# A change to a kernel

A Trainium2 kernel in Tile for eight cores. Each change is traced through the code before it is run; then its result is given, and at the end why.

## The inputs

From the reference program:

~~~python
D_MODEL = 1024
BATCH = 1
SEQ = 2048
DEPTH = 1
GRID_W = 64
CTX_LEN = 256
FOURIER_WIDTH = D_MODEL // 4
FOURIER_GROUPS = 4
FOURIER_GROUP_DIM = FOURIER_WIDTH // FOURIER_GROUPS
RET_WIDTH = D_MODEL - FOURIER_WIDTH
RET_HEADS = 6
RET_V_DIM = RET_WIDTH // RET_HEADS
RET_QK_DIM = RET_V_DIM // 2
RET_QK_WIDTH = RET_HEADS * RET_QK_DIM
RET_CHUNK = 128
ROPE_BASE = 10000.0
D_FF = -(-8 * D_MODEL // (3 * 256)) * 256
PROJ_WIDTH = FOURIER_WIDTH + 2 * RET_QK_WIDTH + 2 * RET_WIDTH
LN_EPS = 1e-6
DEEPNORM_ALPHA = (2.0 * DEPTH) ** 0.25
DEEPNORM_BETA = (8.0 * DEPTH) ** -0.25
kernel_name = "hymba_fnet_retnet_deepnorm_dit"
F32 = jnp.float32
_first_inputs = setup_float32
_narrow_inputs = setup_float32
~~~

The reference program's inputs, by name, type and shape, before any split over the cores:

~~~text
x: bfloat16 [1, 2048, 1024]
c: bfloat16 [1, 1024]
ctx: bfloat16 [1, 256, 1024]
c_ctx: bfloat16 [1024]
w_mod: bfloat16 [1, 1024, 6144]
b_mod: bfloat16 [1, 6144]
w_in: bfloat16 [1, 1024, 2560]
w_out: bfloat16 [1, 1024, 1024]
decay_fwd: bfloat16 [1, 6]
decay_bwd: bfloat16 [1, 6]
ln1_g: bfloat16 [1, 1024]
ln1_b: bfloat16 [1, 1024]
w_ffn_gate: bfloat16 [1, 1024, 2816]
w_ffn_up: bfloat16 [1, 1024, 2816]
w_ffn_down: bfloat16 [1, 2816, 1024]
ln2_g: bfloat16 [1, 1024]
ln2_b: bfloat16 [1, 1024]
~~~

## The kernel

This version passes the check below. Parts that the changes do not touch are left out, as marked.

~~~python
import numpy as np
import ml_dtypes
from contextlib import ExitStack
import concourse.bass as bass
import concourse.tile as tile
from concourse import mybir
from concourse.libnrt import PhysicalAddress, get_dma_mask_from_physical, logical_to_physical_core_id
BF = mybir.dt.bfloat16
F32 = mybir.dt.float32
ACTF = mybir.ActivationFunctionType
ALU = mybir.AluOpType
ALPHA = 2.0 ** 0.25
EPS = 1e-6
GROUPS = [list(range(8))]
NB = ml_dtypes.bfloat16
def input_shard_spec():
    return {"x": (None, ("core_a", "core_b", "hbm"), None)}
def _tables():
    N = 2048
    n = np.arange(1024)
    dft = np.zeros((8, 8, 128, 512), np.float64)
    for i in range(8):
# ... lines 23 to 65 left out
    ident = np.eye(128)
    return (dft.astype(NB), cb.astype(NB), rope.astype(NB).reshape(8, 128, 512), small.astype(NB), ident.astype(NB))
def kernel(tc, ins, outs):
# ... lines 69 to 71 left out
    dft_d = nc.inline_tensor(dft_np, name="dft_tab")
# ... lines 73 to 79 left out
    V, A, G, T, S = nc.vector, nc.scalar, nc.gpsimd, nc.tensor, nc.sync
    E = mybir.EngineType
    IO = dict(allow_small_or_imprecise_dtypes=True)
    with ExitStack() as es:
        P = es.enter_context(tc.sbuf_pool(name="persist", bufs=1))
        PS = es.enter_context(tc.psum_pool(name="ps", bufs=1))
        W2 = es.enter_context(tc.sbuf_pool(name="ffnw", bufs=1))
        es.enter_context(tc.manual_schedule(engines={E.PE, E.DVE, E.Activation, E.Pool, E.SP}))
        def ps(tag, shape=(128, 512), dt=F32):
            return PS.tile(list(shape), dt, name=tag, tag=tag, bufs=4 if tag == "y" else 2)
        ident = P.tile([128, 128], BF, name="ident")
        ident32 = P.tile([16, 16], F32, name="ident32")
        x_sb = [P.tile([128, 1024], BF, name=f"x{t}") for t in range(2)]
        mixT = P.tile([128, 8, 256], BF, name="mixT")
        modT = P.tile([128, 16, 2], F32, name="modT")
        mod2T = P.tile([128, 16], F32, name="mod2T")
        gt2b = P.tile([128, 1024], BF, name="gt2b")
        x1 = [P.tile([128, 1024], BF, name=f"x1_{t}") for t in range(2)]
        u2T = P.tile([128, 8, 256], BF, name="u2T")
        eps_t = P.tile([128, 1], F32, name="eps")
        eps_a = P.tile([128, 1], F32, name="epsa")
        mhalf = P.tile([128, 6], F32, name="mhalf")
        sel = P.tile([8, 4, 128], BF, name="sel")
        gtb = P.tile([8, 512], BF, name="gtb")
        mall2 = P.tile([8, 512], F32, name="mall2")
        ph1 = ExitStack()
        Bp = ph1.enter_context(tc.sbuf_pool(name="phB", bufs=1))
        phA = ExitStack()
        Q = phA.enter_context(tc.sbuf_pool(name="phA", bufs=1))
        ctx_sb = [Q.tile([128, 1024], BF, name=f"ctx{t}") for t in range(2)]
        hat_ = Q.tile([128, 2, 1024], BF, name="hatx", tag="hat", bufs=1)
        hat = [hat_[:, t, :] for t in range(2)]
        wctx = Q.tile([128, 8, 288], BF, name="wctx")
        c_sb = Q.tile([16, 128], BF, name="c_sb")
        zeros = mixT[:, 0:2, :].rearrange("p a b -> p (a b)")
        ones = P.tile([1, 32], BF, name="ones")
        wm1 = Q.tile([128, 8, 256], BF, name="wm1", tag="w256", bufs=3)
        bm1 = Q.tile([1, 256], BF, name="bm1")
        rope = Q.tile([128, 2, 2, 2, 64], BF, name="rope")
        small = Bp.tile([128, 126], BF, name="small")
        lgin = Bp.tile([128, 12], BF, name="lgin")
        bm2 = Q.tile([1, 512], BF, name="bm2")
        cbt = Bp.tile([128, 2, 128], BF, name="cbt")
        msg = Bp.tile([128, 1376], BF, name="msg")
        recv = Bp.tile([128, 8, 1376], BF, name="recv")
# ... lines 125 to 129 left out
        A.dma_start(out=c_sb[0:8, :], in_=ins["c"][0].rearrange("(k p) -> k p", p=128))
        A.dma_start(out=c_sb[8:16, :], in_=ins["c_ctx"][:].rearrange("(k p) -> k p", p=128))
        A.dma_start(out=ident[:], in_=ident_d[:, :])
        S.dma_start(out=x_sb[0][:], in_=x_d[0:128, :])
        S.dma_start(out=x_sb[1][:], in_=x_d[128:256, :])
        A.preload_act_table_set("natural_log_exp_and_others")
        pid = nc.sync.partition_id()
        pidg = nc.gpsimd.partition_id()
        S.dma_start(out=wm1[:], in_=wm_v[:, :, bass.ds(pid * 256, 256)])
        S.dma_start(out=bm1[:], in_=ins["b_mod"][:, bass.ds(pid * 256, 256)])
        S.dma_start(out=ident32[:], in_=ident32_d[:, :])
        sc_sb = Bp.tile([128, 8, 32], BF, name="sc_sb")
        mrow = Q.tile([128, 64], F32, name="mrow")
# ... lines 143 to 149 left out
        def warm(tag, n, cols=512):
            p_ = ps(tag)
            for _ in range(n):
                T.matmul(p_[:, 0:cols], lhsT=zeros[:, 0:128], rhs=zeros[:, 0:cols], start=True, stop=True)
        def load_w(name, c0, n):
            t_ = Q.tile([128, 8, n], BF, name=name, tag="w256" if n == 256 else "wp", bufs=3 if n == 256 else 2)
            S.dma_start(out=t_[:], in_=w_in_v[:, :, c0:c0 + n])
            return t_
        def load_w768(t_, c0, i):
            S.dma_start(out=t_[:, :, i * 384:(i + 1) * 384], in_=w_in_v[:, :, c0 + i * 384:c0 + (i + 1) * 384])
            return t_[:, :, i * 384:(i + 1) * 384]
        wk = load_w("wk", 640, 384)
        S.dma_start(out=lgin[:, 0:6], in_=ins["decay_fwd"][:, :].to_broadcast([128, 6]))
        S.dma_start(out=lgin[:, 6:12], in_=ins["decay_bwd"][:, :].to_broadcast([128, 6]))
        S.dma_start(out=small[:], in_=small_d[bass.ds(pid, 1)].rearrange("o p c -> (o p) c"))
        S.dma_start(out=rope[:].rearrange("p a b c d -> p (a b c d)"),
                    in_=rope_d[bass.ds(pid, 1)].rearrange("o p c -> (o p) c"))
        zpos = Bp.tile([128, 2, 2], F32, name="zpos")
        G.iota(zpos[:, 0, :], [[-128, 2]], base=255, channel_multiplier=-1, **IO)
        G.iota(zpos[:, 1, :], [[128, 2]], base=0, channel_multiplier=1, **IO)
        ex = Q.tile([128, 256], F32, name="ex")
        G.iota(ex[0:64, :], [[1, 256]], base=1, channel_multiplier=0, **IO)
        G.iota(ex[64:128, :], [[-1, 256]], base=256, channel_multiplier=0, **IO)
        rel = Q.tile([128, 3, 128], F32, name="rel")
        G.iota(rel[:, 0:2, :], [[128, 2], [1, 128]], base=0, channel_multiplier=-1, **IO)
        G.iota(rel[:, 2, :], [[-1, 128]], base=128, channel_multiplier=1, **IO)
        relA = Q.tile([128, 128], F32, name="relA")
        relB = Q.tile([128, 128], F32, name="relB")
        G.tensor_scalar(out=relA[:], in0=rel[:, 0, :], scalar1=0.0, scalar2=None, op0=ALU.max)
        G.tensor_scalar(out=relB[:], in0=rel[:, 0, :], scalar1=-1.0, scalar2=0.0, op0=ALU.mult, op1=ALU.max)
        def stats(st, hh, src):
            V.bn_stats(out=st[:, hh, :], in_=src)
        def new_st(tag, n=2):
            st = P.tile([128, n, 6], F32, name="st" + tag, tag=f"st{n}", bufs=4)
            mv = P.tile([128, 2], F32, name="mv" + tag, tag="mv", bufs=4)
            rs = P.tile([128, 1], F32, name="rs" + tag, tag="rs", bufs=4)
            return st, mv, rs
        def aggr_ln(st, mv, rs, eps=None):
            V.bn_aggr(out=mv[:], in_=st[:].rearrange("p a b -> p (a b)"))
            A.activation(out=rs[:], in_=mv[:, 1:2], func=ACTF.Ln, bias=(eps_t if eps is None else eps)[:])
            A.activation(out=rs[:], in_=rs[:], func=ACTF.Exp, scale=-0.5)
        def aggr_pow(st, mv, rs, eps):
            V.bn_aggr(out=mv[:], in_=st[:].rearrange("p a b -> p (a b)"))
            V.tensor_scalar_add(rs[:], mv[:, 1:2], eps)
            G.tensor_tensor(out=rs[:], in0=rs[:], in1=mhalf[:, 0:1], op=ALU.pow)
        def normalize(dst, src, mv, rs):
            V.tensor_scalar(out=dst, in0=src, scalar1=mv[:, 0:1], scalar2=rs[:], op0=ALU.subtract, op1=ALU.mult)
        def halves(tl):
            return tl[:, 0:512], tl[:, 512:1024]
        e_sb = Q.tile([128, 2, 8], F32, name="e_sb")
        mall = Q.tile([16, 256], F32, name="mall")
        trp = {}
        def transposes(nm, src, t):
            for half in range(2):
                if t == 0:
                    trp[nm, half] = ps("y", (128, 4, 256), BF)
                for k in range(4):
                    T.transpose(trp[nm, half][:, k, t * 128:(t + 1) * 128],
                                src[:, (half * 4 + k) * 128:(half * 4 + k + 1) * 128], ident[:])
        def modulate(nm, dst, ci):
            for kk in range(8):
                src = trp[nm, kk // 4][:, kk % 4, :]
                if kk >= 4:
                    A.activation(out=dst[:, kk, :], in_=src, func=ACTF.Identity,
                                 bias=modT[:, kk, ci:ci + 1], scale=modT[:, 8 + kk, ci:ci + 1])
                else:
                    V.tensor_scalar(out=dst[:, kk, :], in0=src, scalar1=modT[:, 8 + kk, ci:ci + 1],
                                    scalar2=modT[:, kk, ci:ci + 1], op0=ALU.mult, op1=ALU.add)
        lg = Bp.tile([128, 12], F32, name="lg")
        lt1 = Bp.tile([128, 12], F32, name="lt1")
        lgp = Bp.tile([128, 6], F32, name="lgp")
        lgs = Bp.tile([128, 6], F32, name="lgs")
        zt = Bp.tile([128, 2, 2, 6], F32, name="zt")
        wcmb = Bp.tile([128, 9, 6], F32, name="wcmb")
        xiT = Bp.tile([128, 6, 256], BF, name="xiT")
        D = Bp.tile([128, 6, 2, 256], BF, name="Dmask")
        diag = Bp.tile([128, 54, 64], BF, name="diag")
        dup = Bp.tile([128, 2, 64], BF, name="dup")
        def mask_off(h):
            A.activation(out=D[:, h, 0, 128:256], in_=rel[:, 1, :], func=ACTF.Exp, scale=lg[:, h:h + 1])
            A.activation(out=D[:, h, 1, 0:128], in_=rel[:, 2, :], func=ACTF.Exp, scale=lg[:, 6 + h:7 + h])
        def mask_diag(h, n):
            A.activation(out=D[:, h:h + n, 0, 0:128], in_=tm[:, h:h + n, :], func=ACTF.Exp)
        def xi_head(h):
            A.activation(out=xiT[:, h, :], in_=ex[:], func=ACTF.Exp, scale=lgp[:, h:h + 1])
        def diags(s0, s1):
            n = (s1 - s0) * 6
            G.tensor_tensor(out=diag[:, s0 * 6:s1 * 6, :], in0=dup[:, 0, :].unsqueeze(1).to_broadcast([128, n, 64]),
                            in1=wcmb[:, s0:s1, :].rearrange("p s h -> p (s h)").unsqueeze(2).to_broadcast([128, n, 64]), op=ALU.mult)
        with tc.collective(replica_groups=GROUPS, shared_outs=[mall[:]], sems=1) as cc:
            warm("y", 7)
# ... lines 241 to 253 left out
            stats(st1[0], 1, x_sb[1][:, 512:1024])
            def gemv(p_, n, w, bias):
                for k in range(8):
                    for j in range(4):
                        T.matmul(p_[32 * j:32 * j + 32, 0:n], lhsT=sc_sb[:, k, :], rhs=w(k, j), start=k == 0, stop=False)
                for j in range(4):
                    T.matmul(p_[32 * j:32 * j + 32, 0:n], lhsT=ones[:], rhs=bias[:, j * n:(j + 1) * n], start=False, stop=True)
            def bcast(dst, src, rows, n, sem):
                inc = 0
                for j in range(4):
                    inc += cc.remote_dma_broadcast_einops(dst[:, j * n:(j + 1) * n], src[32 * j:32 * j + rows, :],
                                                          remote_sem=sem, repeat="R p f -> S (R p) f")
                cc.wait_inc(sem, inc, acquire=[dst[:]])
            pm = ps("a")
            gemv(pm, 64, lambda k, j: wm1[:, k, 64 * j:64 * j + 64], bm1)
# ... lines 269 to 275 left out
            wvt = Bp.tile([128, 8, 768], BF, name="wvt", tag="wv", bufs=1)
# ... lines 277 to 284 left out
        for i in range(2):
            t_ = Q.tile([128, 8, 256], BF, name=f"wm2_{i}", tag="w256", bufs=3)
            S.dma_start(out=t_[:], in_=wm_v[:, :, bass.ds(pid * 512 + 2048 + 256 * i, 256)])
            wm2.append(t_)
        S.dma_start(out=bm2[:], in_=ins["b_mod"][:, bass.ds(pid * 512 + 2048, 512)])
        wgt_ = Bp.tile([128, 8, 768], BF, name="wgt", tag="wv", bufs=1)
        wgt = []
        def big(name, shape):
            return W2.tile(shape, BF, name=name, tag="fw", bufs=4)
        tm = W2.tile([128, 16, 128], F32, name="dtmp", tag="fw", bufs=4)
        dft = big("dft", [128, 8, 512])
# ... lines 296 to 301 left out
        V.tensor_copy(out=modT[:, 0:8, :].rearrange("p (r j) c -> p j r c", j=2), in_=pmt[:, :, 0:4, :])
        V.tensor_scalar_add(modT[:, 8:16, :].rearrange("p (r j) c -> p j r c", j=2), pmt[:, :, 4:8, :], 1.0)
        uT = Bp.tile([128, 8, 256], BF, name="uT")
# ... lines 305 to 307 left out
        V.tensor_scalar(out=lt1[:], in0=lgin[:], scalar1=-1.0, scalar2=None, op0=ALU.mult)
        V.tensor_tensor(out=lt1[:], in0=lgin[:], in1=lt1[:], op=ALU.min)
        A.activation(out=lt1[:], in_=lt1[:], func=ACTF.Exp)
        A.activation(out=lt1[:], in_=lt1[:], func=ACTF.Ln, bias=1.0)
        V.tensor_scalar(out=lg[:], in0=lgin[:], scalar1=0.0, scalar2=None, op0=ALU.min)
        V.tensor_tensor(out=lg[:], in0=lg[:], in1=lt1[:], op=ALU.subtract)
        V.tensor_copy(out=lgp[0:64, :], in_=lg[0:64, 0:6])
        V.tensor_copy(out=lgp[64:128, :], in_=lg[64:128, 6:12])
        for q in range(2):
            for hf in range(2):
                sl = slice(64 * hf, 64 * hf + 64)
                V.tensor_copy(out=lgs[sl, q::2], in_=lg[sl, 6 * (q ^ hf) + q:6 * (q ^ hf) + 6:2])
        V.tensor_tensor(out=wcmb[:], in0=lgs[:].unsqueeze(1).to_broadcast([128, 9, 6]),
                        in1=small[:, 0:54].rearrange("p (s h) -> p s h", s=9), op=ALU.mult)
        A.activation(out=wcmb[:], in_=wcmb[:], func=ACTF.Exp)
        V.tensor_tensor(out=wcmb[:], in0=wcmb[:], in1=small[:, 54:108].rearrange("p (s h) -> p s h", s=9), op=ALU.mult)
# ... lines 324 to 327 left out
        A.activation(out=zt[:], in_=zt[:], func=ACTF.Exp)
        def proj_mm(wt, ts, n, tag="a"):
            p_ = [ps(tag) for _ in ts]
            for k in range(8):
                for i, t in enumerate(ts):
                    T.matmul(p_[i][:, 0:n], lhsT=uT[:, k, t * 128:(t + 1) * 128], rhs=wt[:, k, :], start=k == 0, stop=k == 7)
            return p_
        def rope_raw(psrc, nm):
            raw = Q.tile([128, 384], BF, name="raw" + nm, tag="raw", bufs=2)
            A.copy(out=raw[:], in_=psrc[:, 0:384])
            return raw
        def do_rope(raw, t, qk, nm):
            t1 = Q.tile([128, 6, 64], BF, name="rt1" + nm, tag="rt1", bufs=2)
            t2 = Q.tile([128, 6, 2, 2, 16], BF, name="rt2" + nm, tag="rt2", bufs=2)
            r = Bp.tile([128, 6, 64], BF, name="r" + nm)
            raw3 = raw[:].rearrange("p (h e) -> p h e", h=6)
            V.tensor_tensor(out=t1[:], in0=raw3, in1=rope[:, t, qk, 0, :].unsqueeze(1).to_broadcast([128, 6, 64]), op=ALU.mult)
            raw5 = raw[:].rearrange("p (h a b e) -> p h a b e", h=6, a=2, b=2)
            sn = rope[:, t, qk, 1, :].rearrange("p (a b e) -> p a b e", a=2, b=2)
            for b in range(2):
                V.tensor_tensor(out=t2[:, :, :, b, :], in0=raw5[:, :, :, 1 - b, :],
                                in1=sn[:, :, b, :].unsqueeze(1).to_broadcast([128, 6, 2, 16]), op=ALU.mult)
            V.tensor_tensor(out=r[:].rearrange("p h e -> p (h e)"), in0=t1[:].rearrange("p h e -> p (h e)"),
                            in1=t2[:].rearrange("p h a b e -> p (h a b e)"), op=ALU.add)
            return r
        k_r, kz = [], []
        def k_scaled(t):
            z_ = Bp.tile([128, 6, 2, 64], BF, name=f"kz{t}")
            for d in range(2):
                G.tensor_tensor(out=z_[:, :, d, :], in0=k_r[t][:],
                                in1=zt[:, d, t, :].unsqueeze(2).to_broadcast([128, 6, 64]), op=ALU.mult)
            kz.append(z_)
        qkT = Bp.tile([128, 2, 3, 256], BF, name="qkT")
        def qk_transpose(i, src, tag="b"):
            pt = ps(tag, (128, 4, 256), BF)
            for pr in range(3):
                for t in range(2):
                    T.transpose(pt[:, pr, t * 128:(t + 1) * 128],
                                src[t][:, 2 * pr:2 * pr + 2, :].rearrange("p h e -> p (h e)"), ident[:])
            A.copy(out=qkT[:, i], in_=pt[:, 0:3, :])
        sg = [Bp.tile([128, 768], BF, name=f"sg{t}") for t in range(2)]
        eg = Bp.tile([128, 768], F32, name="eg")
        sgm = Bp.tile([128, 768], BF, name="sgm")
        cst = Bp.tile([128, 8, 96], BF, name="cst")
        def gate_proj(i, t):
            p_, = proj_mm(wgt[i], (t,), 384, "a" if t == 0 or i == 1 else "b")
            A.copy(out=sg[t][:, i * 384:(i + 1) * 384], in_=p_[:, 0:384])
            A.activation(out=eg[:, i * 384:(i + 1) * 384], in_=p_[:, 0:384], func=ACTF.Exp, scale=-1.0)
        def gate_sig(c0, cw):
            A.activation(out=eg[:, c0:c0 + cw], in_=eg[:, c0:c0 + cw], func=ACTF.Ln, bias=1.0)
            A.activation(out=sgm[:, c0:c0 + cw], in_=eg[:, c0:c0 + cw], func=ACTF.Exp, scale=-1.0)
        v_sb = [Bp.tile([128, 768], BF, name=f"v{t}") for t in range(2)]
        cst_ = [new_st("c0"), new_st("c1")]
        def ctx_stats(t):
            stats(cst_[t][0], 0, ctx_sb[t][:, 0:512])
            stats(cst_[t][0], 1, ctx_sb[t][:, 512:1024])
            aggr_ln(*cst_[t])
        def v_proj(i, t):
            p_, = proj_mm(wv[i], (t,), 384, "b")
            A.copy(out=v_sb[t][:, i * 384:(i + 1) * 384], in_=p_[:, 0:384])
        def f_proj(t):
            p_, = proj_mm(wf, (t,), 256, "b")
            A.copy(out=msg[:, 864 + 256 * t:1120 + 256 * t], in_=p_[:, 0:256])
        zu = Bp.tile([128, 4, 3], F32, name="zu")
        zum = Bp.tile([128, 4, 6], F32, name="zum")
        ztf = zt[:].rearrange("p d t h -> p (d t) h")
        mrow2 = Q.tile([1, 512], F32, name="mrow2")
        with tc.collective(replica_groups=GROUPS, shared_outs=[recv[:], mall2[:]], sems=2) as cc:
# ... lines 396 to 421 left out
            ucT = Q.tile([128, 8, 256], BF, name="ucT", tag="hat", bufs=1)
            modulate("c", ucT, 1)
            diags(6, 9)
            for j in range(3):
                V.tensor_tensor(out=zum[:], in0=ztf,
                                in1=small[:, 108 + 6 * j:114 + 6 * j].unsqueeze(1).to_broadcast([128, 4, 6]), op=ALU.mult)
                V.tensor_reduce(out=zu[:, :, j:j + 1], in_=zum[:], op=ALU.add, axis=mybir.AxisListType.X)
            v_proj(1, 1)
            f_proj(0)
            for h in range(6):
                A.activation(out=tm[:, h, :], in_=relB[:], func=ACTF.Identity, scale=lg[:, 6 + h:7 + h])
            mask_off(3)
            for i, r in enumerate((0, 1, 6, 7)):
# ... lines 435 to 440 left out
            for t in range(2):
                z_ = Bp.tile([128, 3, 2, 64], BF, name=f"kcz{t}")
# ... lines 443 to 446 left out
                v_ = Bp.tile([128, 96], BF, name=f"vc{t}")
                A.copy(out=v_[:], in_=pcs[t][:, 192:288])
                vc.append(v_)
            f_proj(1)
            xi_head(0)
            pkv = [ps("a"), ps("a")]
            for h in range(6):
                dst = pkv[h // 4][:, (h % 4) * 128:(h % 4 + 1) * 128]
                for t in range(2):
                    T.matmul(dst, lhsT=kz[t][:, h].rearrange("p a b -> p (a b)"), rhs=v_sb[t][:, h * 128:(h + 1) * 128],
                             start=t == 0, stop=t == 1)
            for j in range(3):
# ... lines 459 to 461 left out
            V.tensor_copy(out=msg[:, 0:512], in_=pkv[0][:])
            A.copy(out=msg[:, 512:864], in_=pkv[1][:, 0:352])
            inc = cc.remote_dma_broadcast_einops(recv[:], msg[:], remote_sem=cc.sems[0], repeat="R p f -> S p R f")
            G.tensor_copy(out=dft[0:1, 0, 0:1], in_=ident[0:1, 0:1])
            S.dma_start(out=dft[:], in_=dft_d[bass.ds(pid, 1)].rearrange("o a p c -> p (o a) c"))
            qk_transpose(1, k_r, "y")
            q_r = []
            for h in range(6):
                V.scalar_tensor_tensor(out=tm[:, h, :], in0=relA[:], scalar=lg[:, h:h + 1], in1=tm[:, h, :], op0=ALU.mult, op1=ALU.add)
            for t in range(2):
                p_, = proj_mm(wq, (t,), 384, "b")
                raw = rope_raw(p_, f"q{t}")
                if t == 0:
                    mask_diag(0, 6)
                q_r.append(do_rope(raw, t, 0, f"q{t}"))
            mask_off(4)
            mask_off(5)
            V.tensor_copy(out=D[:, :, 1, 128:256], in_=D[:, :, 0, 0:128])
            pm2 = ps("a")
            gemv(pm2, 128, lambda k, j: wm2[j // 2][:, k, 128 * (j % 2):128 * (j % 2) + 128], bm2)
            for j in range(4):
                V.tensor_copy(out=mrow2[:, 128 * j:128 * j + 128], in_=pm2[32 * j:32 * j + 1, 0:128])
            inc2 = cc.remote_dma_broadcast_einops(mall2[:], mrow2[:], remote_sem=cc.sems[1], repeat="R p f -> S (R p) f")
            cc.wait_inc(cc.sems[0], inc, acquire=[recv[:]])
            G.tensor_copy(out=cst[:], in_=recv[:, :, 768:864])
            cc.wait_inc(cc.sems[1], inc2, acquire=[mall2[:]])
        for i in range(2):
            G.tensor_copy(out=wo[i][0:1, 0, 0:1], in_=ident[0:1, 0:1])
            S.dma_start(out=wo[i][:], in_=wo_v[:, 4 * i:4 * i + 4, :])
        gt1b = Bp.tile([128, 1024], BF, name="gt1b")
        def gt_mm(i, tag):
            pp = [ps(tag) for hh in range(2)]
            for hh in range(2):
                T.matmul(pp[hh][:], lhsT=sel[:, 2 * i + hh, :], rhs=gtb[:], start=True, stop=True)
            return pp
        def gt_copy(pp, dst):
            for hh in range(2):
                A.copy(out=dst[:, hh * 512:(hh + 1) * 512], in_=pp[hh][:])
        gate_proj(0, 0)
        for h in (1, 2):
            xi_head(h)
        qk_transpose(0, q_r)
        gate_proj(1, 0)
        def scores(h2, tag):
            pp = [ps(tag, (128, 2, 256)) for b in range(2)]
            for l in range(2):
                for b in range(2):
                    T.matmul(pp[b][:, l, :], lhsT=qkT[64 * b:64 * b + 64, 1, h2, l * 128:(l + 1) * 128],
                             rhs=qkT[64 * b:64 * b + 64, 0, h2, :], start=True, stop=True)
            for b in range(2):
                V.tensor_tensor(out=D[:, 2 * h2 + b], in0=pp[b][:], in1=D[:, 2 * h2 + b], op=ALU.mult)
        q3T = Bp.tile([128, 6, 256], BF, name="q3T")
        q3v = q3T[:].rearrange("p (m b) r -> p b m r", b=2)
        xiv = xiT[:].rearrange("p (m b) r -> p b m r", b=2)
        def cross_q(m0, mn, tag):
            pp = [ps(tag, (128, 2, 256)) for b in range(2)]
            for m in range(mn):
                for b in range(2):
                    T.matmul(pp[b][:, m, :], lhsT=dup[64 * b:64 * b + 64].rearrange("p a b -> p (a b)"),
                             rhs=qkT[64 * b:64 * b + 64, 0, m0 + m, :], start=True, stop=True)
            for b in range(2):
                V.tensor_tensor(out=q3v[:, b, m0:m0 + mn], in0=pp[b][:, 0:mn, :], in1=xiv[:, b, m0:m0 + mn], op=ALU.mult)
        scores(0, "b")
        scores(1, "y")
        scores(2, "y")
        for h in (3, 4, 5):
            xi_head(h)
        cross_q(0, 2, "b")
        gate_sig(0, 768)
        G.tensor_tensor(out=sg[0][:], in0=sg[0][:], in1=sgm[:], op=ALU.mult)
        G.tensor_scalar(out=gtb[:], in0=mall2[:], scalar1=1.0 / ALPHA, scalar2=None, op0=ALU.mult)
        def fold_wo(eng, ks):
            for k in ks:
                eng.tensor_tensor(out=wo[k // 4][:, k % 4, :], in0=wo[k // 4][:, k % 4, :], in1=gt1b[:], op=ALU.mult)
        phA.close()
        Q = ph1.enter_context(tc.sbuf_pool(name="phC", bufs=1, reuse_waits="tile"))
        fw = []
        def load_ffn(gi, a_):
            S.dma_start(out=a_[:, 0], in_=wg_v[:, :, gi * 256:(gi + 1) * 256])
            S.dma_start(out=a_[:, 1], in_=wu_v[:, :, gi * 256:(gi + 1) * 256])
            fw.append(a_)
        lnb1 = Q.tile([128, 2, 1024], BF, name="lnb1")
        for i, nme in enumerate(["ln1_g", "ln1_b"]):
            S.dma_start(out=lnb1[:, i, :], in_=ins[nme][:, :].to_broadcast([128, 1024]))
        for gi in range(4):
            load_ffn(gi, big(f"g{gi}", [128, 2, 8, 256]) if gi in (0, 3) else Q.tile([128, 2, 8, 256], BF, name=f"g{gi}"))
        cst_f = cst[:].rearrange("p a b -> p (a b)")
        fp = Q.tile([128, 2, 4, 512], BF, name="fpm")
        S_sb = Q.tile([128, 3, 2, 128], BF, name="S_sb")
        pS = [ps("a"), ps("a")]
        for m in range(3):
            for s in range(9):
                for b in range(2):
                    hh = 2 * m + b
                    rhs = recv[:, s, hh * 128:(hh + 1) * 128] if s < 8 else cst_f[:, hh * 128:(hh + 1) * 128]
                    for d in range(2):
                        src = slice(64 * (d ^ b), 64 * (d ^ b) + 64)
                        T.matmul(pS[b][64 * d:64 * d + 64, m * 128:(m + 1) * 128], lhsT=diag[src, s * 6 + hh, :],
                                 rhs=rhs[src, :], start=s == 0 and m == 0, stop=s == 8 and m == 2)
        cross_q(2, 1, "b")
        for b in range(2):
            A.copy(out=S_sb[:, :, b, :], in_=pS[b][:, 0:384].rearrange("p (m e) -> p m e", m=3))
        y = [[ps("y"), ps("y")] for t in range(2)]
        for t in range(2):
            for h in range(6):
# ... lines 567 to 569 left out
        V.tensor_tensor(out=fp[:, 0], in0=recv[:, 0:4, 864:1376], in1=recv[:, 4:8, 864:1376], op=ALU.add)
        V.tensor_tensor(out=fp[:, 1], in0=recv[:, 0:4, 864:1376], in1=recv[:, 4:8, 864:1376], op=ALU.subtract)
        yg = [Q.tile([128, 768], BF, name=f"yg{t}") for t in range(2)]
        ss = [Q.tile([128, 6], F32, name=f"ss{t}") for t in range(2)]
        def ysl(t, h):
            return y[t][h // 4][:, (h % 4) * 128:(h % 4 + 1) * 128]
        def cross(t):
            for h in range(6):
                T.matmul(ysl(t, h), lhsT=q3T[:, h, t * 128:(t + 1) * 128], rhs=S_sb[:, h // 2, h % 2, :],
                         start=False, stop=h in (3, 5))
        def group_norm(t):
            for h in range(6):
                junk = Q.tile([128, 128], F32, name="junk", tag="junk", bufs=2)
                A.activation(out=junk[:], in_=ysl(t, h), func=ACTF.Square, scale=128.0 ** -0.5, accum_out=ss[t][:, h:h + 1])
            A.activation(out=ss[t][:], in_=ss[t][:], func=ACTF.Ln, bias=eps_t[:])
            A.activation(out=ss[t][:], in_=ss[t][:], func=ACTF.Exp, scale=-0.5)
        def mix_mm(t, half, tag):
            pt = ps(tag, (128, 8, 128), BF)
            for h in range(3):
                T.transpose(pt[:, h, :], yg[t][:, (3 * half + h) * 128:(3 * half + h + 1) * 128], ident[:])
            return pt
        def mix_copy(t, half, pt):
            A.copy(out=mixT[:, 2 + 3 * half:5 + 3 * half, t * 128:(t + 1) * 128], in_=pt[:, 0:3, :])
        cross(0)
        cross(1)
        pg1 = gt_mm(0, "b")
        group_norm(0)
        for h in range(6):
            V.scalar_tensor_tensor(out=yg[0][:, h * 128:(h + 1) * 128], in0=ysl(0, h),
                                   scalar=ss[0][:, h:h + 1], in1=sg[0][:, h * 128:(h + 1) * 128], op0=ALU.mult, op1=ALU.mult)
        gt_copy(pg1, gt1b)
        fold_wo(G, (3, 7))
        fold_wo(V, (0, 1, 2, 4, 5, 6))
        pf = []
        def dft_mm(ct):
            p_ = ps("a")
            for q in range(2):
                for rt in range(8):
                    T.matmul(p_[:, q * 256:(q + 1) * 256],
                             lhsT=fp[:, q, rt // 2, (rt % 2) * 256 + ct * 128:(rt % 2) * 256 + ct * 128 + 128],
                             rhs=dft[:, rt, q * 256:(q + 1) * 256], start=rt == 0, stop=rt == 7)
            a_sb = Q.tile([128, 2, 2, 128], BF, name=f"a_sb{ct}")
            A.copy(out=a_sb[:].rearrange("p a b c -> p (a b c)"), in_=p_[:])
            pf.append(a_sb)
        dft_mm(0)
        dft_mm(1)
        pts = [mix_mm(0, 0, "b"), mix_mm(0, 1, "a")]
        mix_copy(0, 0, pts[0])
        mix_copy(0, 1, pts[1])
        gate_proj(0, 1)
        pmt2 = ps("b", (128, 4, 8))
        for j in range(4):
            T.transpose(pmt2[:, j, :], mall2[:, j * 128:(j + 1) * 128], ident32[0:8, 0:8])
        V.tensor_copy(out=mod2T[:, 0:8].rearrange("p (r j) -> p j r", j=4), in_=pmt2[:, :, 2:4])
        V.tensor_scalar_add(mod2T[:, 8:16].rearrange("p (r j) -> p j r", j=4), pmt2[:, :, 4:6], 1.0)
        for ct in range(2):
            p2 = ps("b", (128, 2, 128))
            for cs in range(2):
                T.matmul(p2[:], lhsT=cbt[:, cs, :], rhs=pf[ct][:, :, cs, :], start=cs == 0, stop=cs == 1)
            V.tensor_copy(out=mixT[:, ct, :].rearrange("p (m q) -> p q m", q=2), in_=p2[:])
        group_norm(1)
        for h in range(6):
            A.activation(out=yg[1][:, h * 128:(h + 1) * 128], in_=ysl(1, h), func=ACTF.Identity, scale=ss[1][:, h:h + 1])
        gate_sig(0, 384)
        G.tensor_tensor(out=sg[1][:, 0:384], in0=sg[1][:, 0:384], in1=sgm[:, 0:384], op=ALU.mult)
        G.tensor_tensor(out=yg[1][:, 0:384], in0=yg[1][:, 0:384], in1=sg[1][:, 0:384], op=ALU.mult)
        def affine(pz, st, tag, pool, lnb, dst, n=1, done=None, act=True):
            if act:
                aggr_ln(*st, eps_a)
            else:
                aggr_pow(*st, EPS / (ALPHA * ALPHA))
            nm = P.tile([128, 1], F32, name="nm" + tag, tag="nm", bufs=4)
            w = 512 // n
            sl = [slice(i * w, (i + 1) * w) for i in range(n)]
            z = [pool.tile([128, 512], BF, name="zn", tag="zn", bufs=4) for hh in range(2)]
            mu, rs = st[1][:, 0:1], st[2][:]
            for i in range(n):
                V.scalar_tensor_tensor(out=z[0][:, sl[i]], in0=pz[0][:, sl[i]], scalar=mu, in1=lnb[:, 0, sl[i]],
                                       op0=ALU.subtract, op1=ALU.mult)
            V.tensor_scalar(out=nm[:], in0=mu, scalar1=rs, scalar2=-1.0, op0=ALU.mult, op1=ALU.mult)
            for i in range(n):
                A.activation(out=z[1][:, sl[i]], in_=pz[1][:, sl[i]], func=ACTF.Identity, scale=rs, bias=nm[:])
            for i in range(n):
                V.scalar_tensor_tensor(out=dst(0, i), in0=z[0][:, sl[i]], scalar=rs, in1=lnb[:, 1, sl[i]], op0=ALU.mult, op1=ALU.add)
            for i in range(n):
                hs = slice(512 + i * w, 512 + (i + 1) * w)
                V.tensor_tensor(out=z[1][:, sl[i]], in0=z[1][:, sl[i]], in1=lnb[:, 0, hs], op=ALU.mult)
                if done and i == 0:
                    done()
                V.tensor_tensor(out=dst(1, i), in0=z[1][:, sl[i]], in1=lnb[:, 1, hs], op=ALU.add)
        def out_mm(pz, res, terms, n, after=None):
            for c0, cw in [(0, 512), (512, 512)] if n == 1 else [(512, 256), (0, 512), (768, 256)]:
                p_ = pz[c0 // 512][:, c0 % 512:c0 % 512 + cw]
                T.matmul(p_, lhsT=ident[:], rhs=res[:, c0:c0 + cw], start=True, stop=False)
                for j, (l_, r_) in enumerate(terms):
                    T.matmul(p_, lhsT=l_, rhs=r_[:, c0:c0 + cw], start=False, stop=j == len(terms) - 1)
                if after:
                    after(c0, p_)
        pzs = [[ps("y"), ps("y")] for t in range(2)]
        s0, s1 = new_st("p0", 3), new_st("p1")
        blk0 = []
        def blk_stats(c0, p_):
            stats(s0[0], len(blk0), p_)
            blk0.append(c0)
        out_mm(pzs[0], x_sb[0], [(mixT[:, k, 0:128], wo[k // 4][:, k % 4, :]) for k in (2, 3, 4, 5, 6, 7, 0, 1)], 2, after=blk_stats)
        def wout1(ks, first, last):
            for hh in range(2):
                if first:
                    T.matmul(pzs[1][hh][:], lhsT=ident[:], rhs=x_sb[1][:, hh * 512:(hh + 1) * 512], start=True, stop=False)
                for k in ks:
                    T.matmul(pzs[1][hh][:], lhsT=mixT[:, k, 128:256], rhs=wo[k // 4][:, k % 4, hh * 512:(hh + 1) * 512],
                             start=False, stop=last and k == ks[-1])
        def ln1_a(t, st, mid=None):
            su = new_st(f"u{t}")
            affine(pzs[t], st, f"a{t}", Q, lnb1, lambda hh, i: x1[t][:, hh * 512:(hh + 1) * 512],
                   done=lambda: stats(su[0], 0, x1[t][:, 0:512]), act=t == 0)
            stats(su[0], 1, x1[t][:, 512:1024])
            if t == 0:
                aggr_ln(*su)
            else:
                aggr_pow(*su, EPS)
            return su
        def ln1_b(t, su):
            h_ = Q.tile([128, 1024], BF, name=f"xh2_{t}")
            pt = [ps("y", (128, 4, 128), BF) for hh in range(2)]
            for hh in range(2):
                normalize(h_[:, hh * 512:(hh + 1) * 512], x1[t][:, hh * 512:(hh + 1) * 512], su[1], su[2])
                for k in range(4 * hh, 4 * hh + 4):
                    T.transpose(pt[hh][:, k % 4, :], h_[:, k * 128:(k + 1) * 128], ident[:])
            return pt
        def ln1_c(t, pt):
            for k in range(8):
                if k >= 4:
                    A.activation(out=u2T[:, k, t * 128:(t + 1) * 128], in_=pt[1][:, k % 4, :], func=ACTF.Identity,
                                 bias=mod2T[:, k:k + 1], scale=mod2T[:, 8 + k:9 + k])
                else:
                    V.tensor_scalar(out=u2T[:, k, t * 128:(t + 1) * 128], in0=pt[0][:, k, :], scalar1=mod2T[:, 8 + k:9 + k],
                                    scalar2=mod2T[:, k:k + 1], op0=ALU.mult, op1=ALU.add)
        def ffn_mm(gi, c0, n):
            pg, pu = ps("a", (128, 2, 256)), ps("b", (128, 2, 256))
            for p_, w_ in ((pg, fw[gi][:, 0]), (pu, fw[gi][:, 1])):
                for sub in range(2):
                    for k in range(8):
                        T.matmul(p_[:, sub, 0:n], lhsT=w_[:, k, sub * 128:(sub + 1) * 128], rhs=u2T[:, k, c0:c0 + n],
                                 start=k == 0, stop=k == 7)
            return pg, pu
        def ffn_act(gi, c0, n, pp):
            s_ = W2.tile([128, 2, 256], BF, name="fs", tag="fs", bufs=2)
            A.activation(out=s_[:, :, 0:n], in_=pp[0][:, :, 0:n], func=ACTF.Silu)
            V.tensor_tensor(out=hT[:, 2 * gi:2 * gi + 2, c0:c0 + n], in0=pp[1][:, :, 0:n], in1=s_[:, :, 0:n], op=ALU.mult)
        hT = W2.tile([128, 22, 256], BF, name="hT")
        pt10 = mix_mm(1, 0, "a")
        mix_copy(1, 0, pt10)
        u0 = ln1_a(0, s0)
        gate_proj(1, 1)
        pgt2 = gt_mm(1, "b")
        gate_sig(384, 384)
        V.tensor_tensor(out=sg[1][:, 384:768], in0=sg[1][:, 384:768], in1=sgm[:, 384:768], op=ALU.mult)
        V.tensor_tensor(out=yg[1][:, 384:768], in0=yg[1][:, 384:768], in1=sg[1][:, 384:768], op=ALU.mult)
        wout1((0, 1, 2, 3, 4), True, False)
        pt11 = mix_mm(1, 1, "a")
        mix_copy(1, 1, pt11)
        gt_copy(pgt2, gt2b)
        wout1((5, 6, 7), False, True)
        pt0 = ln1_b(0, u0)
# ... lines 735 to 750 left out
        R = es.enter_context(tc.sbuf_pool(name="phase2", bufs=1, reuse_waits="tile"))
        wd = [R.tile([128, 2, 1024], BF, name=f"wd{i}") for i in range(11)]
        lnb2 = R.tile([128, 2, 1024], BF, name="lnb2")
        def load_wd(i):
            S.dma_start(out=wd[i][:], in_=wd_v[:, 2 * i:2 * i + 2, :])
        def fold_wd(i):
            for j in range(2):
                V.tensor_tensor(out=wd[i][:, j, :], in0=wd[i][:, j, :], in1=gt2b[:], op=ALU.mult)
# ... lines 759 to 776 left out
        oall = [[R.tile([128, 8, 512 // npcs[t]], BF, name=f"oall{t}{pc}") for pc in range(2 * npcs[t])] for t in range(2)]
        o_ = [[R.tile([128, 512 // npcs[t]], BF, name=f"o{t}{pc}") for pc in range(2 * npcs[t])] for t in range(2)]
        with tc.collective(replica_groups=GROUPS, shared_outs=[oall[t][hh][:] for t in range(2) for hh in range(2 * npcs[t])], sems=6) as cc:
            for t in range(2):
                pz = [ps("y"), ps("y")]
                st = new_st(f"o{t}", 2 + t)
                blk = []
                def block_stats(c0, p_):
                    stats(st[0], len(blk), p_)
                    blk.append(c0)
# ... lines 787 to 808 left out
~~~

## The check

Each version is built for the chip and then run in the instruction-level simulator with its race detector on. The run must end, and the outputs must be finite and agree with the reference within bounds. A version can fail by a data race, a semaphore race, a deadlock, NaN or inf, wrong values, a read of memory that it has not written, or a refusal by the build. The simulator fills memory that was never written with NaN and refuses most reads of bytes that still belong to an earlier tile. Tile gives a tile its slot at its first write; tiles of one tag take their slots in the order in which the code first writes them, while other ready work may be reordered; a deadlock over slots is found when the kernel is built.

## Change 1, to the kernel above

~~~diff
--- before.py
+++ after.py
@@ -165,11 +165,11 @@
         S.dma_start(out=rope[:].rearrange("p a b c d -> p (a b c d)"),
                     in_=rope_d[bass.ds(pid, 1)].rearrange("o p c -> (o p) c"))
         zpos = Bp.tile([128, 2, 2], F32, name="zpos")
+        xpos = Bp.tile([128, 2, 2], F32, name="xpos")
+        G.iota(xpos[:, 0, :], [[128, 2]], base=1, channel_multiplier=1, **IO)
+        G.iota(xpos[:, 1, :], [[-128, 2]], base=256, channel_multiplier=-1, **IO)
         G.iota(zpos[:, 0, :], [[-128, 2]], base=255, channel_multiplier=-1, **IO)
         G.iota(zpos[:, 1, :], [[128, 2]], base=0, channel_multiplier=1, **IO)
-        ex = Q.tile([128, 256], F32, name="ex")
-        G.iota(ex[0:64, :], [[1, 256]], base=1, channel_multiplier=0, **IO)
-        G.iota(ex[64:128, :], [[-1, 256]], base=256, channel_multiplier=0, **IO)
         rel = Q.tile([128, 3, 128], F32, name="rel")
         G.iota(rel[:, 0:2, :], [[128, 2], [1, 128]], base=0, channel_multiplier=-1, **IO)
         G.iota(rel[:, 2, :], [[-1, 128]], base=128, channel_multiplier=1, **IO)
@@ -217,11 +217,10 @@
                                     scalar2=modT[:, kk, ci:ci + 1], op0=ALU.mult, op1=ALU.add)
         lg = Bp.tile([128, 12], F32, name="lg")
         lt1 = Bp.tile([128, 12], F32, name="lt1")
-        lgp = Bp.tile([128, 6], F32, name="lgp")
         lgs = Bp.tile([128, 6], F32, name="lgs")
         zt = Bp.tile([128, 2, 2, 6], F32, name="zt")
         wcmb = Bp.tile([128, 9, 6], F32, name="wcmb")
-        xiT = Bp.tile([128, 6, 256], BF, name="xiT")
+        xt = Bp.tile([128, 2, 2, 6], F32, name="xt")
         D = Bp.tile([128, 6, 2, 256], BF, name="Dmask")
         diag = Bp.tile([128, 54, 64], BF, name="diag")
         dup = Bp.tile([128, 2, 64], BF, name="dup")
@@ -230,8 +229,6 @@
             A.activation(out=D[:, h, 1, 0:128], in_=rel[:, 2, :], func=ACTF.Exp, scale=lg[:, 6 + h:7 + h])
         def mask_diag(h, n):
             A.activation(out=D[:, h:h + n, 0, 0:128], in_=tm[:, h:h + n, :], func=ACTF.Exp)
-        def xi_head(h):
-            A.activation(out=xiT[:, h, :], in_=ex[:], func=ACTF.Exp, scale=lgp[:, h:h + 1])
         def diags(s0, s1):
             n = (s1 - s0) * 6
             G.tensor_tensor(out=diag[:, s0 * 6:s1 * 6, :], in0=dup[:, 0, :].unsqueeze(1).to_broadcast([128, n, 64]),
@@ -311,8 +308,6 @@
         A.activation(out=lt1[:], in_=lt1[:], func=ACTF.Ln, bias=1.0)
         V.tensor_scalar(out=lg[:], in0=lgin[:], scalar1=0.0, scalar2=None, op0=ALU.min)
         V.tensor_tensor(out=lg[:], in0=lg[:], in1=lt1[:], op=ALU.subtract)
-        V.tensor_copy(out=lgp[0:64, :], in_=lg[0:64, 0:6])
-        V.tensor_copy(out=lgp[64:128, :], in_=lg[64:128, 6:12])
         for q in range(2):
             for hf in range(2):
                 sl = slice(64 * hf, 64 * hf + 64)
@@ -358,6 +353,11 @@
                                 in1=zt[:, d, t, :].unsqueeze(2).to_broadcast([128, 6, 64]), op=ALU.mult)
             kz.append(z_)
         qkT = Bp.tile([128, 2, 3, 256], BF, name="qkT")
+        q3 = [Bp.tile([128, 6, 2, 64], BF, name=f"q3_{t}") for t in range(2)]
+        def q_scaled(t):
+            for d in range(2):
+                G.tensor_tensor(out=q3[t][:, :, d, :], in0=q_r[t][:],
+                                in1=xt[:, d, t, :].unsqueeze(2).to_broadcast([128, 6, 64]), op=ALU.mult)
         def qk_transpose(i, src, tag="b"):
             pt = ps(tag, (128, 4, 256), BF)
             for pr in range(3):
@@ -369,8 +369,9 @@
         eg = Bp.tile([128, 768], F32, name="eg")
         sgm = Bp.tile([128, 768], BF, name="sgm")
         cst = Bp.tile([128, 8, 96], BF, name="cst")
-        def gate_proj(i, t):
-            p_, = proj_mm(wgt[i], (t,), 384, "a" if t == 0 or i == 1 else "b")
+        def gate_mm(i, t):
+            return proj_mm(wgt[i], (t,), 384, "a")[0]
+        def gate_raw(i, t, p_):
             A.copy(out=sg[t][:, i * 384:(i + 1) * 384], in_=p_[:, 0:384])
             A.activation(out=eg[:, i * 384:(i + 1) * 384], in_=p_[:, 0:384], func=ACTF.Exp, scale=-1.0)
         def gate_sig(c0, cw):
@@ -426,6 +427,10 @@
                 V.tensor_tensor(out=zum[:], in0=ztf,
                                 in1=small[:, 108 + 6 * j:114 + 6 * j].unsqueeze(1).to_broadcast([128, 4, 6]), op=ALU.mult)
                 V.tensor_reduce(out=zu[:, :, j:j + 1], in_=zum[:], op=ALU.add, axis=mybir.AxisListType.X)
+            for d in range(2):
+                V.tensor_tensor(out=xt[:, d], in0=lg[:, 6 * d:6 * d + 6].unsqueeze(1).to_broadcast([128, 2, 6]),
+                                in1=xpos[:, d, :].unsqueeze(2).to_broadcast([128, 2, 6]), op=ALU.mult)
+            A.activation(out=xt[:], in_=xt[:], func=ACTF.Exp)
             v_proj(1, 1)
             f_proj(0)
             for h in range(6):
@@ -448,7 +453,6 @@
                 A.copy(out=v_[:], in_=pcs[t][:, 192:288])
                 vc.append(v_)
             f_proj(1)
-            xi_head(0)
             pkv = [ps("a"), ps("a")]
             for h in range(6):
                 dst = pkv[h // 4][:, (h % 4) * 128:(h % 4 + 1) * 128]
@@ -462,8 +466,6 @@
             V.tensor_copy(out=msg[:, 0:512], in_=pkv[0][:])
             A.copy(out=msg[:, 512:864], in_=pkv[1][:, 0:352])
             inc = cc.remote_dma_broadcast_einops(recv[:], msg[:], remote_sem=cc.sems[0], repeat="R p f -> S p R f")
-            G.tensor_copy(out=dft[0:1, 0, 0:1], in_=ident[0:1, 0:1])
-            S.dma_start(out=dft[:], in_=dft_d[bass.ds(pid, 1)].rearrange("o a p c -> p (o a) c"))
             qk_transpose(1, k_r, "y")
             q_r = []
             for h in range(6):
@@ -474,6 +476,7 @@
                 if t == 0:
                     mask_diag(0, 6)
                 q_r.append(do_rope(raw, t, 0, f"q{t}"))
+                q_scaled(t)
             mask_off(4)
             mask_off(5)
             V.tensor_copy(out=D[:, :, 1, 128:256], in_=D[:, :, 0, 0:128])
@@ -482,6 +485,8 @@
             for j in range(4):
                 V.tensor_copy(out=mrow2[:, 128 * j:128 * j + 128], in_=pm2[32 * j:32 * j + 1, 0:128])
             inc2 = cc.remote_dma_broadcast_einops(mall2[:], mrow2[:], remote_sem=cc.sems[1], repeat="R p f -> S (R p) f")
+            G.tensor_copy(out=dft[0:1, 0, 0:1], in_=ident[0:1, 0:1])
+            S.dma_start(out=dft[:], in_=dft_d[bass.ds(pid, 1)].rearrange("o a p c -> p (o a) c"))
             cc.wait_inc(cc.sems[0], inc, acquire=[recv[:]])
             G.tensor_copy(out=cst[:], in_=recv[:, :, 768:864])
             cc.wait_inc(cc.sems[1], inc2, acquire=[mall2[:]])
@@ -497,11 +502,11 @@
         def gt_copy(pp, dst):
             for hh in range(2):
                 A.copy(out=dst[:, hh * 512:(hh + 1) * 512], in_=pp[hh][:])
-        gate_proj(0, 0)
-        for h in (1, 2):
-            xi_head(h)
+        pg0 = gate_mm(0, 0)
         qk_transpose(0, q_r)
-        gate_proj(1, 0)
+        pg1 = gate_mm(1, 0)
+        gate_raw(0, 0, pg0)
+        gate_raw(1, 0, pg1)
         def scores(h2, tag):
             pp = [ps(tag, (128, 2, 256)) for b in range(2)]
             for l in range(2):
@@ -511,25 +516,20 @@
             for b in range(2):
                 V.tensor_tensor(out=D[:, 2 * h2 + b], in0=pp[b][:], in1=D[:, 2 * h2 + b], op=ALU.mult)
         q3T = Bp.tile([128, 6, 256], BF, name="q3T")
-        q3v = q3T[:].rearrange("p (m b) r -> p b m r", b=2)
-        xiv = xiT[:].rearrange("p (m b) r -> p b m r", b=2)
-        def cross_q(m0, mn, tag):
-            pp = [ps(tag, (128, 2, 256)) for b in range(2)]
-            for m in range(mn):
-                for b in range(2):
-                    T.matmul(pp[b][:, m, :], lhsT=dup[64 * b:64 * b + 64].rearrange("p a b -> p (a b)"),
-                             rhs=qkT[64 * b:64 * b + 64, 0, m0 + m, :], start=True, stop=True)
-            for b in range(2):
-                V.tensor_tensor(out=q3v[:, b, m0:m0 + mn], in0=pp[b][:, 0:mn, :], in1=xiv[:, b, m0:m0 + mn], op=ALU.mult)
+        def cross_q(m):
+            pp = ps("b", (128, 4, 256), BF)
+            for j in range(3):
+                for t in range(2):
+                    T.transpose(pp[:, j, t * 128:(t + 1) * 128], q3[t][:, 3 * m + j].rearrange("p a b -> p (a b)"), ident[:])
+            A.copy(out=q3T[:, 3 * m:3 * m + 3, :], in_=pp[:, 0:3, :])
         scores(0, "b")
         scores(1, "y")
         scores(2, "y")
-        for h in (3, 4, 5):
-            xi_head(h)
-        cross_q(0, 2, "b")
+        cross_q(0)
+        cross_q(1)
         gate_sig(0, 768)
         G.tensor_tensor(out=sg[0][:], in0=sg[0][:], in1=sgm[:], op=ALU.mult)
-        G.tensor_scalar(out=gtb[:], in0=mall2[:], scalar1=1.0 / ALPHA, scalar2=None, op0=ALU.mult)
+        V.tensor_scalar(out=gtb[:], in0=mall2[:], scalar1=1.0 / ALPHA, scalar2=None, op0=ALU.mult)
         def fold_wo(eng, ks):
             for k in ks:
                 eng.tensor_tensor(out=wo[k // 4][:, k % 4, :], in0=wo[k // 4][:, k % 4, :], in1=gt1b[:], op=ALU.mult)
@@ -558,7 +558,6 @@
                         src = slice(64 * (d ^ b), 64 * (d ^ b) + 64)
                         T.matmul(pS[b][64 * d:64 * d + 64, m * 128:(m + 1) * 128], lhsT=diag[src, s * 6 + hh, :],
                                  rhs=rhs[src, :], start=s == 0 and m == 0, stop=s == 8 and m == 2)
-        cross_q(2, 1, "b")
         for b in range(2):
             A.copy(out=S_sb[:, :, b, :], in_=pS[b][:, 0:384].rearrange("p (m e) -> p m e", m=3))
         y = [[ps("y"), ps("y")] for t in range(2)]
@@ -579,7 +578,11 @@
                          start=False, stop=h in (3, 5))
         def group_norm(t):
             for h in range(6):
-                junk = Q.tile([128, 128], F32, name="junk", tag="junk", bufs=2)
+                junk = Q.tile([128, 128], F32, name="junk", tag="junk", bufs=4)
+                if t == 0 and h > 3:
+                    V.scalar_tensor_tensor(out=junk[:], in0=ysl(t, h), scalar=1.0 / 128.0, in1=ysl(t, h), op0=ALU.mult,
+                                           op1=ALU.mult, accum_out=ss[t][:, h:h + 1])
+                    continue
                 A.activation(out=junk[:], in_=ysl(t, h), func=ACTF.Square, scale=128.0 ** -0.5, accum_out=ss[t][:, h:h + 1])
             A.activation(out=ss[t][:], in_=ss[t][:], func=ACTF.Ln, bias=eps_t[:])
             A.activation(out=ss[t][:], in_=ss[t][:], func=ACTF.Exp, scale=-0.5)
@@ -592,12 +595,12 @@
             A.copy(out=mixT[:, 2 + 3 * half:5 + 3 * half, t * 128:(t + 1) * 128], in_=pt[:, 0:3, :])
         cross(0)
         cross(1)
-        pg1 = gt_mm(0, "b")
+        pgt1 = gt_mm(0, "b")
         group_norm(0)
         for h in range(6):
             V.scalar_tensor_tensor(out=yg[0][:, h * 128:(h + 1) * 128], in0=ysl(0, h),
                                    scalar=ss[0][:, h:h + 1], in1=sg[0][:, h * 128:(h + 1) * 128], op0=ALU.mult, op1=ALU.mult)
-        gt_copy(pg1, gt1b)
+        gt_copy(pgt1, gt1b)
         fold_wo(G, (3, 7))
         fold_wo(V, (0, 1, 2, 4, 5, 6))
         pf = []
@@ -613,11 +616,11 @@
             pf.append(a_sb)
         dft_mm(0)
         dft_mm(1)
-        pts = [mix_mm(0, 0, "b"), mix_mm(0, 1, "a")]
+        pts = [mix_mm(0, 0, "b"), mix_mm(0, 1, "b")]
         mix_copy(0, 0, pts[0])
         mix_copy(0, 1, pts[1])
-        gate_proj(0, 1)
-        pmt2 = ps("b", (128, 4, 8))
+        pg = gate_mm(0, 1)
+        pmt2 = ps("a", (128, 4, 8))
         for j in range(4):
             T.transpose(pmt2[:, j, :], mall2[:, j * 128:(j + 1) * 128], ident32[0:8, 0:8])
         V.tensor_copy(out=mod2T[:, 0:8].rearrange("p (r j) -> p j r", j=4), in_=pmt2[:, :, 2:4])
@@ -627,13 +630,14 @@
             for cs in range(2):
                 T.matmul(p2[:], lhsT=cbt[:, cs, :], rhs=pf[ct][:, :, cs, :], start=cs == 0, stop=cs == 1)
             V.tensor_copy(out=mixT[:, ct, :].rearrange("p (m q) -> p q m", q=2), in_=p2[:])
+        gate_raw(0, 1, pg)
         group_norm(1)
         for h in range(6):
             A.activation(out=yg[1][:, h * 128:(h + 1) * 128], in_=ysl(1, h), func=ACTF.Identity, scale=ss[1][:, h:h + 1])
         gate_sig(0, 384)
         G.tensor_tensor(out=sg[1][:, 0:384], in0=sg[1][:, 0:384], in1=sgm[:, 0:384], op=ALU.mult)
         G.tensor_tensor(out=yg[1][:, 0:384], in0=yg[1][:, 0:384], in1=sg[1][:, 0:384], op=ALU.mult)
-        def affine(pz, st, tag, pool, lnb, dst, n=1, done=None, act=True):
+        def affine(pz, st, tag, pool, lnb, dst, n=1, done=None, act=True, mid=None):
             if act:
                 aggr_ln(*st, eps_a)
             else:
@@ -649,6 +653,8 @@
             V.tensor_scalar(out=nm[:], in0=mu, scalar1=rs, scalar2=-1.0, op0=ALU.mult, op1=ALU.mult)
             for i in range(n):
                 A.activation(out=z[1][:, sl[i]], in_=pz[1][:, sl[i]], func=ACTF.Identity, scale=rs, bias=nm[:])
+            if mid:
+                mid()
             for i in range(n):
                 V.scalar_tensor_tensor(out=dst(0, i), in0=z[0][:, sl[i]], scalar=rs, in1=lnb[:, 1, sl[i]], op0=ALU.mult, op1=ALU.add)
             for i in range(n):
@@ -682,8 +688,11 @@
         def ln1_a(t, st, mid=None):
             su = new_st(f"u{t}")
             affine(pzs[t], st, f"a{t}", Q, lnb1, lambda hh, i: x1[t][:, hh * 512:(hh + 1) * 512],
-                   done=lambda: stats(su[0], 0, x1[t][:, 0:512]), act=t == 0)
+                   done=lambda: stats(su[0], 0, x1[t][:, 0:512]), act=t == 0, mid=mid)
             stats(su[0], 1, x1[t][:, 512:1024])
+            if t == 0:
+                V.tensor_tensor(out=sg[1][:, 384:768], in0=sg[1][:, 384:768], in1=sgm[:, 384:768], op=ALU.mult)
+                V.tensor_tensor(out=yg[1][:, 384:768], in0=yg[1][:, 384:768], in1=sg[1][:, 384:768], op=ALU.mult)
             if t == 0:
                 aggr_ln(*su)
             else:
@@ -718,14 +727,14 @@
             A.activation(out=s_[:, :, 0:n], in_=pp[0][:, :, 0:n], func=ACTF.Silu)
             V.tensor_tensor(out=hT[:, 2 * gi:2 * gi + 2, c0:c0 + n], in0=pp[1][:, :, 0:n], in1=s_[:, :, 0:n], op=ALU.mult)
         hT = W2.tile([128, 22, 256], BF, name="hT")
+        pg = gate_mm(1, 1)
         pt10 = mix_mm(1, 0, "a")
-        mix_copy(1, 0, pt10)
-        u0 = ln1_a(0, s0)
-        gate_proj(1, 1)
         pgt2 = gt_mm(1, "b")
-        gate_sig(384, 384)
-        V.tensor_tensor(out=sg[1][:, 384:768], in0=sg[1][:, 384:768], in1=sgm[:, 384:768], op=ALU.mult)
-        V.tensor_tensor(out=yg[1][:, 384:768], in0=yg[1][:, 384:768], in1=sg[1][:, 384:768], op=ALU.mult)
+        def late_gate():
+            gate_raw(1, 1, pg)
+            gate_sig(384, 384)
+            mix_copy(1, 0, pt10)
+        u0 = ln1_a(0, s0, late_gate)
         wout1((0, 1, 2, 3, 4), True, False)
         pt11 = mix_mm(1, 1, "a")
         mix_copy(1, 1, pt11)
~~~

### Trace

1. The hunks, in order.
 - `xpos` [128,2,2] F32 is added in Bp with two iotas; `ex` (Q, 1024 B) and its iotas go.
 - `lgp` and `xiT` go; `xt` [128,2,2,6] is added; `xi_head` and the `lgp` copies go.
 - `q3[t]` [128,6,2,64] and `q_scaled` are added.
 - `gate_proj` splits into `gate_mm` (always tag "a") and `gate_raw`.
 - `xt` is computed beside `zu`.
 - The `dft` touch and load move below the second broadcast.
 - `q_scaled(t)` joins the q loop.
 - Gates around `qk_transpose(0, q_r)` are reordered.
 - `cross_q` becomes six transposes and one copy on tag "b", called for m=0,1; `cross_q(2, 1, "b")` goes.
 - `gtb` scaling moves from G to V.
 - `group_norm` gets `bufs=4` for junk and a V branch for t=0, h>3.
 - `pg1` is renamed `pgt1`; `pts[1]` takes "b", `pmt2` takes "a", and `gate_raw(0, 1, pg)` comes after the `p2` loop.
 - `affine` and `ln1_a` carry `mid`; the second half of the t=1 gate runs inside `ln1_a(0, ...)`.

2. Is the new decay table the same function? The old exponent for row r was r+1 on partitions 0:64 and 256-r on 64:128. The new forward values are 1+128t+p: t=0,p=0 gives 1; t=0,p=127 gives 128; t=1,p=127 gives 256. The backward values are 256-128t-p: 256, then 129, and finally 1. With r=128t+p these agree. `lg[:, 6 * d:6 * d + 6]` selects forward or backward as `lgp` did. Both operands broadcast to [128,2,6], which matches `xt[:, d]`. The Exp precedes every `q_scaled`.

3. Are q3 and q3T complete before `cross`? `q_scaled(0)` and `q_scaled(1)` each write d=0 and d=1, so all 768 columns of each `q3[t]` are filled from `q_r[t]`, already appended. On G the operands are all SBUF, as GpSimd requires. In `cross_q(m)`, m=0 covers heads 0,1,2 and m=1 heads 3,4,5. Each transpose input [128,128] puts d*64+e on the output partition and t*128.. on the columns. `S_sb` also has d on the partition halves, from `pS[b][64 * d:64 * d + 64`. The PSUM tile is 4*256*2 = 2048 B, one bank, and only three of its four rows are read, the three written. The copy fills q3T[:, 0:3] and then [:, 3:6]. All six heads exist without the removed call.

4. Do tags "a" and "b" (two slots each) form a cycle? At the first gates, `pm2` was read into `mrow2` before `pg0`. Then `pg0` and `pg1` are the two live "a" tiles, `qk_transpose` uses "b", and both gate reads precede `pS`. For "b": `scores(0)` takes two, read by V; `cross_q(0)` and `cross_q(1)` take one each and are copied by ACT. `pgt1` takes two, released by `gt_copy` ahead of the two `pts`, which `mix_copy` frees before the two `p2`.

5. Later "a" tiles: the two dft results are copied, then `pg` and `pmt2` hold both slots. No third "a" is written before `pmt2` and `pg` have been read. Then `pg` and `pt10` hold both, read in `late_gate`; `pt11` comes after that. `pgt2` holds both "b" slots until `gt_copy`, with no other printed "b" between. No writer is ahead of the reader that frees its slot.

6. Does `late_gate` close a loop between engines? ACT runs the statistics, the z[1] activations, `gate_raw(1,1)`, `gate_sig` and `mix_copy(1,0)`. Its PE inputs `pg` and `pt10` were issued before `ln1_a`. V then multiplies `sg[1]` and `yg[1]` columns 384:768 after those ACT writes. PE's `wout1` and `mix_mm(1, 1, "a")` only consume these results. `late_gate` runs while `pg` still names the `gate_mm(1, 1)` tile; `pg` in `ffn_mm` is local. No engine waits on something behind it. The call for t=1 is in lines left out, so its `mid` argument is unseen.

7. Does moving the dft load break the "fw" slots? The touch `dft[0:1, 0, 0:1]` still comes before the touches of `wo[i]`, so tm, dft, wo keep their printed order. The load precedes `dft_mm`, the printed consumer. The two `wait_inc` calls still follow both broadcasts, with the same `inc` and `inc2`; no printed wait was removed. `gtb` on V reads SBUF `mall2` after its acquire.

8. Space: `xiT` (3072 B) is exchanged for `q3` (2*1536 B); xt and xpos are small, and `lgp` goes. Two more junk buffers add 1024 B to phC. The pool total cannot be formed from the printed lines, and the growth is small.

9. The new V branch in `group_norm`: `V.scalar_tensor_tensor(out=junk[:], in0=ysl(t, h), scalar=1.0 / 128.0, in1=ysl(t, h), ...)`. Where do the two inputs lie? `ysl` returns `y[t][h // 4][:, ...]`, and `y` is `[[ps("y"), ps("y")] for t in range(2)]`, from `psum_pool`. For t=0, h=4 both are columns 0:128 of y[0][1]; for h=5 both are columns 128:256. Thus one VectorE instruction takes two PSUM tensor inputs.

10. Is it excused as a repeated address, or as a scalar? The Trainium skill's page "PSUM — Partial Sum Buffer" says a VectorE instruction may take at most one tensor input from PSUM, and that the chip reads the second as zeros without an error. Its exceptions are pointer scalars and the paired match instructions. Here the scalar is an immediate, and both in0 and in1 are [128,128] tensors, so neither exception fits. Equal addresses are not among the exceptions. The other printed V instructions on y, such as `in0=ysl(0, h)` with `in1=sg[0][...]`, have only one PSUM input.

11. What would follow if it were built and the second input read as zero? The product is 0 everywhere, so `ss[0][:, 4:5]` and `ss[0][:, 5:6]` become 0. Then Ln of the eps_t bias and Exp with scale -0.5 give an inverse root of eps alone, instead of that of the mean square. Heads 4 and 5 of `yg[0]` would be scaled far too high, finite but wrong. This is certain on every schedule.

12. Remaining points: the sum otherwise matches, since Square with scale 128**-0.5 gives y*y/128. `ss` columns 0 to 3 still come from ACT. All four junk uses are scratch.

13. Weighing: the tag order, decay table, transposes and moved waits close. The one fault is the operand pair of step 9, met at build time if operand legality is checked there, before any execution could show wrong sums. A refusal is the leading forecast; wrong values are next if the build lets it through and the simulator follows the chip, and a pass remains possible if neither models the rule.

Verdict before the run: the build refuses it (chance of passing: 22 in 100).

### Result

The version was refused by the build.

~~~text
AssertionError: scalar_tensor_tensor: in0 and in1 cannot both be in PSUM; an instruction reads at most one non-scalar input from PSUM (copy one to SBUF first)
~~~

## Trying a fix

Step 9 found this fault. The message's `in0` and `in1` are the two `ysl(t, h)` operands of `scalar_tensor_tensor` in `group_norm`, reached for t=0, h=4 and 5. One operand must come from SBUF; no other printed VectorE instruction takes two PSUM tensors.

~~~diff
--- before.py
+++ after.py
@@ -581,5 +581,6 @@
                 junk = Q.tile([128, 128], F32, name="junk", tag="junk", bufs=4)
                 if t == 0 and h > 3:
-                    V.scalar_tensor_tensor(out=junk[:], in0=ysl(t, h), scalar=1.0 / 128.0, in1=ysl(t, h), op0=ALU.mult,
+                    V.tensor_copy(out=junk[:], in_=ysl(t, h))
+                    V.scalar_tensor_tensor(out=junk[:], in0=ysl(t, h), scalar=1.0 / 128.0, in1=junk[:], op0=ALU.mult,
                                            op1=ALU.mult, accum_out=ss[t][:, h:h + 1])
                     continue
~~~

The copy keeps the F32 values in `junk`, so the product reads one PSUM and one SBUF tensor and still gives y*y/128. Output and `in1` coincide exactly, as the `tm` update already does, and no tile or byte of space is added. The remaining risks are the meaning of `accum_out`, the phC total with four junk buffers, and a later fault that the build had not reached. None appears in the printed lines, so a pass is likely. Chance of passing: 82 in 100.

The patched version passed the check.

The run confirms that reading one operand through `junk` in SBUF is accepted by the build and gives values within bounds; the patched version was not run on a chip. The patch cures the fault: each instruction now has one PSUM input. It gives up a single VectorE instruction for each of heads 4 and 5, but keeps both heads on V. The pass covers all hunks of the change together, so none is proven alone.

## Why change 1 failed

The rule that decides is the build's own: a VectorE instruction may take at most one non-scalar input from PSUM. The Trainium skill's page "PSUM — Partial Sum Buffer" states the same limit for the chip, and reading the same bytes twice is no exception there. Before the change these lines were protected because every head went through the `Square` activation, which reads `ysl(t, h)` once and squares it inside ScalarE.

On a chip. The build refuses this version, so no program exists and nothing reaches a chip.

The trace in hindsight. The forecast was right. Step 9 decided it, by tracing both inputs to `ps("y")`; step 10 closed the exceptions. Step 12 is false in "All four junk uses": `group_norm` makes six `junk` tiles per call, for t=0 four used on ACT and two on V; four is only `bufs`. Step 7 rested partly on left-out lines, since the creation of `wo` is not printed. Step 6 left open the t=1 call of `ln1_a`, also not printed, and its "ACT runs the statistics" is inexact: `bn_stats` and `bn_aggr` are issued on V, and ACT runs only the Ln and Exp of `aggr_ln`. The patched version differs from the failing one only in this branch, so its pass bears out the outcome of steps 2 to 8 for the check: tags, tables, transposes and the moved load raised no further fault. The wrong values of step 11 were not run.

To carry over. When a change adds a VectorE instruction with two tensor inputs, for example to replace a one-input ScalarE square-and-sum, trace each tensor input to its pool. At most one may be in PSUM, even when both name the same slice.
